# A change to a kernel

A Trainium2 kernel in Tile for eight cores. Each change is traced through the code before it is run; then its result is given, and at the end why.

## The inputs

From the reference program:

~~~python
D_MODEL = 2048
BATCH = 1
SEQ = 128
DEPTH = 1
DEC_BATCH = 1
DEC_SEQ = 128
PAST_LEN = 128
GRID_W = 64
EPS = 1e-6
D_FF = 4 * D_MODEL
HG_HEADS = 8
HG_DK = 128
HG_DV = 128
HG_F = HG_HEADS * HG_DK
HG_V = HG_HEADS * HG_DV
HG_CHUNK = 16
CM_GROUPS = 8
CM_GROUP_DIM = 128
CM_W = CM_GROUPS * CM_GROUP_DIM
CM_CHUNK = 128
GDN_HEADS = 8
GDN_DK = 128
GDN_DV = 128
GDN_K = GDN_HEADS * GDN_DK
GDN_V = GDN_HEADS * GDN_DV
GDN_QKV = 2 * GDN_K + GDN_V
GDN_CHUNK = 64
CONV_K = 3
IN_SIZES = (HG_F, HG_V, HG_V, HG_F, HG_F,
            CM_W, CM_W,
            GDN_QKV, GDN_V, 2 * GDN_HEADS, 2 * GDN_HEADS,
            3 * D_MODEL)
IN_DIM = sum(IN_SIZES)
kernel_name = 'hybrid_hgrn2_gmlp_gdn_diffusion_step'
_first_inputs = setup_float32
_narrow_inputs = setup_float32
~~~

The reference program's inputs, by name, type and shape, before any split over the cores:

~~~text
x_prompt: bfloat16 [1, 128, 2048]
x_sample: bfloat16 [1, 128, 2048]
c: bfloat16 [1, 2048]
state_hgrn: bfloat16 [1, 1, 2, 8, 128, 128]
state_gdn: bfloat16 [1, 1, 2, 8, 128, 128]
c_ctx: bfloat16 [2048]
norm1_g: bfloat16 [1, 2048]
norm2_g: bfloat16 [1, 2048]
w_mod: bfloat16 [1, 2048, 12288]
b_mod: bfloat16 [1, 12288]
w_in: bfloat16 [1, 2048, 17440]
hg_lb: bfloat16 [1, 2, 1024]
hg_onorm_g: bfloat16 [1, 128]
cm_vnorm_g: bfloat16 [1, 1024]
cm_ws: bfloat16 [1, 8, 128, 128]
cm_bs: bfloat16 [1, 8, 128]
gdn_conv: bfloat16 [1, 3, 3, 3072]
gdn_A_log: bfloat16 [1, 2, 8]
gdn_dt_bias: bfloat16 [1, 2, 8]
gdn_onorm_g: bfloat16 [1, 128]
w_br_hg: bfloat16 [1, 1024, 2048]
w_br_cm: bfloat16 [1, 1024, 2048]
w_br_gdn: bfloat16 [1, 1024, 2048]
w_out: bfloat16 [1, 2048, 2048]
w_ff1: bfloat16 [1, 2048, 8192]
w_ff2: bfloat16 [1, 8192, 2048]
final_g: bfloat16 [2048]
~~~

## The kernel

This version passes the check below. Parts that the changes do not touch are left out, as marked.

~~~python
import contextlib
import numpy as np
import ml_dtypes
from concourse import mybir
# ... lines 5 to 10 stand in the diff
AX = ("core_a", "core_b", "hbm")
EPS = 1e-6
SEC0 = 3072
DIR0 = (0, 1024, 2048)
# ... lines 15 to 20 stand in the diff
    return {
        "state_hgrn": (None, None, None, AX, None, None),
        "state_gdn": (None, None, None, AX, None, None),
        "norm1_g": (None, AX),
# ... lines 25 to 30 left out
        "w_br_hg": (None, None, AX),
        "w_br_cm": (None, None, AX),
        "w_br_gdn": (None, None, AX),
        "w_out": (None, None, AX),
# ... lines 35 to 38 left out
def _consts():
    i = np.arange(128)
    r, c = i[:, None], i[None, :]
    tri = np.stack([r >= c, r <= c, r < c, r > c, np.ones((128, 128), bool)], 1).astype(np.float32)
    lev = np.zeros((128, 2, 8, 128), np.float32)
    msk = np.zeros((128, 2, 8, 128), np.float32)
    for l in range(NL):
        h = 1 << l
        B = 2 * h
        mid = (i // B) * B + h
        late = i >= mid
        same = (r // B) == (c // B)
        m = mid[None, :]
        lt = late[None, :]
        lev[:, 0, l] = np.where(lt, (r >= m) & (r <= c), (r > c) & (r < m))
        lev[:, 1, l] = np.where(lt, (r >= m) & (r < c), (r >= c) & (r < m))
        msk[:, 0, l] = same & (~late)[:, None] & late[None, :]
        msk[:, 1, l] = same & late[:, None] & (~late)[None, :]
    lev[:, 0, 7] = r <= c
# ... lines 58 to 71 stand in the diff
    w_in = ins["w_in"][0]
    w_mod = ins["w_mod"][0]
    es = contextlib.ExitStack()
    with es:
        cp = es.enter_context(tc.sbuf_pool(name="cp", bufs=1))
        ar = es.enter_context(tc.sbuf_pool(name="ar", bufs=1))
        sp = es.enter_context(tc.sbuf_pool(name="sp", bufs=1))
        wk = es.enter_context(tc.sbuf_pool(name="wk", bufs=2))
        pF = es.enter_context(tc.psum_pool(name="pF", bufs=2))
        pG = es.enter_context(tc.psum_pool(name="pG", bufs=3))
        pH = es.enter_context(tc.psum_pool(name="pH", bufs=2))
        pC = es.enter_context(tc.psum_pool(name="pC", bufs=1))
        es.enter_context(tc.manual_schedule())
        def act(out, in_, f, **kw):
            return A.activation(out=out, in_=in_, func=f, **kw)
        def ag(o, i, **kw):
            with tc.collective(replica_groups=G8, shared_outs=[o], sems=1) as cc:
                (r,) = cc.sems
                n = cc.remote_dma_broadcast_einops(o, i, remote_sem=r, **kw)
                cc.wait_inc(r, n, acquire=[o])
        def bank(pool, dt=F32):
# ... lines 93 to 98 stand in the diff
        A.dma_start(out=vca[0:16, :], in_=ins["c_ctx"][:].rearrange("(k p) -> k p", p=128))
        A.dma_start(out=vca[16:32, :], in_=ins["c"][0].rearrange("(k p) -> k p", p=128))
        A.dma_start(out=idb[:], in_=d_id[:, :])
        xs = [ar.tile([128, 2048], BF, name="xs%d" % t, offset=65536 + 4096 * t) for t in range(2)]
        S.dma_start(out=xs[0][:], in_=ins["x_prompt"][0])
        S.dma_start(out=xs[1][:], in_=ins["x_sample"][0])
        pid = S.partition_id()
        vpid = V.partition_id()
        bm = ins["b_mod"][0].rearrange("(c d) -> c d", c=6)
        cw = ins["gdn_conv"][0].rearrange("a b c -> (a b) c")
        wmr = w_mod.rearrange("(k p) (c d) -> p k c d", p=128, c=6)
        wir = w_in.rearrange("(k p) c -> p k c", p=128)
# ... lines 111 to 136 stand in the diff
        wsr = sp.tile([128, 128], BF, name="wsr")
        P.dma_start(out=wsr[:], in_=ins["cm_ws"][0, 0])
        bsb = cp.tile([128, 128], BF, name="bsb")
        P.dma_start(out=bsb[:], in_=ins["cm_bs"][0, 0].partition_broadcast(128))
        fgb = cp.tile([128, 256], BF, name="fgb")
        P.dma_start(out=fgb[:], in_=ins["final_g"][:].partition_broadcast(128))
        sth = sp.tile([128, 2, 128], BF, name="sth")
        P.dma_start(out=sth[:], in_=ins["state_hgrn"][0, 0, :, 0].rearrange("d k v -> k d v"))
        stg = sp.tile([128, 2, 128], BF, name="stg")
# ... lines 146 to 151 stand in the diff
        cva = sp.tile([128, 32], F32, name="cva")
        V.tensor_copy(cva[:], psv[:, 0:32])
        cs = sp.tile([128, 16, 2], BF, name="cs")
        ce = sp.tile([128, 32], F32, name="ce")
        V.tensor_scalar(ce[:], cva[:], -60.0, None, op0=ALU.max)
        act(ce[:], ce[:], ACT.Exp, scale=-1.0)
        V.tensor_scalar(ce[:], ce[:], 1.0, None, op0=ALU.add)
# ... lines 159 to 162 left out
        xn = [ar.tile([128, 2048], BF, name="xn%d" % t, offset=73728 + 4096 * t) for t in range(2)]
        xT = ar.tile([128, 2, 16, 128], BF, name="xT", offset=81920)
        for t_ in range(2):
            act(xn[t_][:], xs[t_][:], ACT.Square, accum_out=ssx[:, t_:t_ + 1])
            act(rsx[:, t_:t_ + 1], ssx[:, t_:t_ + 1], ACT.Ln, scale=1.0 / 2048, bias=EPS)
            act(rsx[:, t_:t_ + 1], rsx[:, t_:t_ + 1], ACT.Exp, scale=-0.5)
            V.tensor_scalar(xn[t_][:], xs[t_][:], rsx[:, t_:t_ + 1], None, op0=ALU.mult)
            for k in range(0, 16, 4):
                ps = bank((pG, pH)[(k // 4) % 2], BF)
# ... lines 172 to 175 left out
        T.transpose(psv[:, 0:46], vcb[:], idb[0:46, 0:46])
        vec = cp.tile([128, 46], F32, name="vec")
        V.tensor_copy(vec[:], psv[:, 0:46])
        bmod = vec[:, 0:12].rearrange("p (t c) -> p t c", t=2)
        G_HG, G_GD, G_CM = vec[:, 16:17], vec[:, 17:18], vec[:, 18:19]
        dg = ar.tile([128, 27, 128], BF, name="dg", offset=98560)
        def mkdg(i, eng):
            eng.tensor_scalar(dg[:, i, :], idb[:], vec[:, 19 + i:20 + i], None, op0=ALU.mult)
        def modmm(ps, o, lhs, k):
            T.matmul(ps[:, o:o + 2], lhsT=lhs, rhs=cs[:, k, :], start=(k == 0), stop=(k == 15))
        psm_ = bank(pF)
        for q in range(4):
            for ct in range(2):
                for k in range(8):
                    o = ((q % 2) * 2 + ct) * 2
                    T.matmul(psm_[:, o:o + 2], lhsT=wmA[q][:, k, ct * 128:(ct + 1) * 128], rhs=cs[:, (q // 2) * 8 + k, :],
                             start=(q == 0 and ct == 0 and k == 0), stop=(q == 3 and ct == 1 and k == 7), skip_group_check=True)
        mA = sp.tile([128, 2, 2, 2], F32, name="mA")
        for ci in range(2):
            V.tensor_tensor(mA[:, ci], psm_[:, ci * 4:ci * 4 + 4].rearrange("p (c t) -> p c t", c=2),
# ... lines 196 to 207 stand in the diff
        for k in range(16):
            for t_ in range(2):
                sc = mgv[:, k // 2, 0, k % 2, t_:t_ + 1]
                sh = mgv[:, k // 2, 1, k % 2, t_:t_ + 1]
                if (k * 2 + t_) % 3 < 2:
                    V.tensor_scalar(hT[:, k, t_], xT[:, t_, k], sc, sh, op0=ALU.mult, op1=ALU.add)
                else:
# ... lines 215 to 248 stand in the diff
        for t_ in range(2):
            for k in range(16):
                T.matmul(psab[:, t_ * 32:t_ * 32 + 32], lhsT=hT[:, k, t_], rhs=wab[:, k, :], start=(k == 0), stop=(k == 15))
        ab = sp.tile([128, 2, 32], F32, name="ab")
        V.tensor_copy(ab[:].rearrange("p t c -> p (t c)"), psab[:, 0:64])
        y8 = sp.tile([128, 2, 2, 2], F32, name="y8")
        alog = cp.tile([128, 2, 2], F32, name="alog")
        for e in range(2):
            V.tensor_copy(alog[:, :, e], alogb[:, :, 1 - e])
            for kd_ in range(2):
                V.tensor_copy(y8[:, kd_, :, e:e + 1], ab[:, :, kd_ * 16 + (1 - e) * 8:kd_ * 16 + (1 - e) * 8 + 8][:, :, bass.ds(vpid, 1)])
        act(alog[:, 0, :], alog[:, 0, :], ACT.Exp)
        V.tensor_tensor(y8[:, 0], y8[:, 0], alog[:, 1, :].unsqueeze(1).to_broadcast([128, 2, 2]), op=ALU.add)
# ... lines 262 to 265 left out
        act(sp8[:], sp8[:], ACT.Exp)
        act(sp8[:], sp8[:], ACT.Ln, bias=1.0)
        V.scalar_tensor_tensor(sp8[:], y8f, 0.0, sp8[:], op0=ALU.max, op1=ALU.add)
        g4 = sp.tile([128, 2, 2], F32, name="g4")
        V.scalar_tensor_tensor(g4[:], sp8[:, 0:4].rearrange("p (t e) -> p t e", t=2), -1.0, alog[:, 0, :].unsqueeze(1).to_broadcast([128, 2, 2]), op0=ALU.mult, op1=ALU.mult)
# ... lines 271 to 275 left out
        SC0 = 8192
# ... lines 277 to 281 left out
        hqs = sp.tile([128, 256], BF, name="hqs")
# ... lines 283 to 294 left out
        act(kdl[:], kdl[:], ACT.Exp)
        nbe = sp.tile([128, 4], F32, name="nbe")
        act(nbe[:], gcs[:, 0:4], ACT.Exp)
        V.tensor_tensor(nbe[:], nbe[:], nbeta[:], op=ALU.mult)
        dTm = ar.tile([128, 4, 128], F32, name="dTm", offset=SC0 + 2048)
        dNm = ar.tile([128, 4, 128], F32, name="dNm", offset=SC0 + 4096)
# ... lines 301 to 304 left out
        act(eG[:].rearrange("p a b -> p (a b)"), psG[:, 256:512], ACT.Exp)
        act(dNm[:], dNm[:], ACT.Exp, scale=-1.0)
        act(dTm[:], dTm[:], ACT.Exp)
        for t_ in range(2):
# ... lines 309 to 335 stand in the diff
            ps = bank(pF)
            for ct in range(2):
                for k in range(16):
# ... lines 339 to 346 stand in the diff
            ps = bank(pF)
            for ct in range(2):
                for k in range(16):
                    modmm(ps, ct * 2, wmB[:, ci, k, ct * 128:(ct + 1) * 128], k)
                    if k % 2:
                        yield
            V.tensor_tensor(mB[:, ci], ps[:, 0:4].rearrange("p (c t) -> p c t", c=2),
                            bmod[:, :, 2 + ci].unsqueeze(2).to_broadcast([128, 2, 2]), op=ALU.add)
# ... lines 355 to 361 left out
                    todo.pop(0)
        def finish_group():
            if todo:
# ... lines 365 to 372 stand in the diff
            d_ = lambda a, b: dg[:, q * 9 + a * 3 + b, :]
            s2 = src[:, 128:256].rearrange("p (r c) -> p r c", r=2)
            o2 = ps[:, 128:256].rearrange("p (r c) -> p r c", r=2)
            mm.append((ps[:, 0:256], d_(1, 1), src))
            mm.append((ps[:, 1:128], d_(1, 0), src[:, 0:127]))
            mm.append((ps[:, 0:127], d_(1, 2), src[:, 1:128]))
            mm.append((o2[:, :, 1:64], d_(1, 0), s2[:, :, 0:63]))
            mm.append((o2[:, :, 0:63], d_(1, 2), s2[:, :, 1:64]))
            for (a, orow, irow) in ((0, 1, 0), (2, 0, 1)):
                mm.append((o2[:, orow, :], d_(a, 1), s2[:, irow, :]))
                mm.append((o2[:, orow, 1:64], d_(a, 0), s2[:, irow, 0:63]))
# ... lines 384 to 428 stand in the diff
        kdec = sp.tile([128, 2, 128], BF, name="kdec")
        qde = sp.tile([128, 2, 128], BF, name="qde")
        stt = sp.tile([128, 4, 128], BF, name="stt")
        og = [ar.tile([128, 8, 3, 128], BF, name="og%d" % t, offset=106752 + 6144 * t) for t in range(2)]
        om = [sp.tile([128, 3, 128], BF, name="om%d" % t) for t in range(2)]
        def bc2(ap):
            return ap.unsqueeze(1).to_broadcast([128, 2, 128])
        def gdn_prep():
            rq = ar.tile([128, 512], F32, name="rq", offset=SC0 + 15360)
            act(rq[:], psl[:], ACT.Ln, scale=0.25, bias=EPS)
            act(rq[:], rq[:], ACT.Exp, scale=-0.5)
            psvt = bank(pG, BF)
            for t_ in range(2):
                T.transpose(psvt[:, t_ * 128:(t_ + 1) * 128], s2t[:, 2, t_ * 128:(t_ + 1) * 128], idb[:])
            yield
            for q in (1, 0):
                V.scalar_tensor_tensor(qk[:, q].rearrange("p a b -> p (a b)"), rq[:, q * 256:(q + 1) * 256], 0.5 * (128 ** -0.5 if q == 0 else 1.0), s2t[:, q], op0=ALU.mult, op1=ALU.mult)
            yield
            psgr = bank(pG)
            for t_ in range(2):
                T.matmul(psgr[:, t_ * 128:(t_ + 1) * 128], lhsT=qk[:, 1, t_], rhs=qk[:, 1, t_], start=True, stop=True)
            for t_ in range(2):
                T.matmul(psgr[:, 256 + t_ * 128:256 + (t_ + 1) * 128], lhsT=qk[:, 1, t_], rhs=qk[:, 0, t_], start=True, stop=True)
            T.transpose(psvt[:, 256:384], qk[:, 1, 0], idb[:])
# ... lines 453 to 458 stand in the diff
            A.copy(AnT[:].rearrange("p a b -> p (a b)"), ps[:])
            yield
            for t_ in range(2):
                V.tensor_tensor(aT[:, 2 * t_:2 * t_ + 2], bc2(psgr[:, 256 + t_ * 128:256 + (t_ + 1) * 128]), dTm[:, 2 * t_:2 * t_ + 2], op=ALU.mult)
            yield
            for j in range(4):
                V.tensor_scalar(rhs[:, j], psvt[:, (j // 2) * 128:(j // 2 + 1) * 128], beta[:, j:j + 1], 0.5, op0=ALU.mult, op1=ALU.mult)
            for e in range(2):
                A.activation(out=kdec[:, e], in_=psvt[:, 256:384], func=ACT.Copy, scale=kdl[:, e:e + 1])
            yield
            psk = bank(pG)
            T.matmul(psk[:, 0:256], lhsT=qk[:, 1, 1], rhs=stg[:].rearrange("p a b -> p (a b)"), start=True, stop=True)
            for e in range(2):
                V.scalar_tensor_tensor(rhs[:, 2 + e], psk[:, (1 - e) * 128:(2 - e) * 128], nbe[:, 2 + e:3 + e], rhs[:, 2 + e], op0=ALU.mult, op1=ALU.add)
            for e in range(2):
                P.tensor_tensor(qde[:, e], qk[:, 0, 1], eG[:, e], op=ALU.mult)
            yield
        def norm_gate(po, w, out, pool):
            s_ = wk.tile([128, 128], BF, name="ngs")
            act(s_[:], po, ACT.Square)
            yield
            ps = bank(pool)
            T.matmul(ps[:, 0:128], lhsT=ones[:], rhs=s_[:], start=True, stop=True)
            r_ = wk.tile([128, 128], F32, name="ngr")
            act(r_[:], ps[:, 0:128], ACT.Ln, scale=1.0 / 128, bias=EPS)
            act(r_[:], r_[:], ACT.Exp, scale=-0.5)
            yield
            V.tensor_tensor(r_[:], r_[:], w, op=ALU.mult)
# ... lines 487 to 519 stand in the diff
            for e in range(2):
                T.matmul(psu[:, e * 128:(e + 1) * 128], lhsT=X[:, 0, e], rhs=rhs[:, 2 * t + e], start=True, stop=True)
            Us = sp.tile([128, 2, 128], BF, name="Us%d" % t)
            A.copy(Us[:].rearrange("p a b -> p (a b)"), psu[:, 0:256])
            yield
            pog = bank(pG)
# ... lines 526 to 531 left out
            else:
                for e in range(2):
                    T.matmul(pog[:, 128 + (1 - e) * 128:256 + (1 - e) * 128], lhsT=kdec[:, e], rhs=Us[:, e], start=True, stop=True)
                A.copy(stt[:, 2:4].rearrange("p a b -> p (a b)"), pog[:, 128:384])
            yield from norm_gate(o, wgo[:, t * 128:(t + 1) * 128], om[t][:, 2], pG)
        def cm():
            psm = bank(pC, BF)
            for t_ in range(2):
                T.transpose(psm[:, t_ * 128:(t_ + 1) * 128], vT[:, t_ * 128:(t_ + 1) * 128], idb[:])
            ssv = sp.tile([128, 2], F32, name="ssv")
            for t_ in range(2):
                junk = wk.tile([128, 128], BF, name="junk")
                act(junk[:], psm[:, t_ * 128:(t_ + 1) * 128], ACT.Square, accum_out=ssv[:, t_:t_ + 1])
            act(ssv[:], ssv[:], ACT.Ln, scale=1.0 / 128, bias=EPS)
            act(ssv[:], ssv[:], ACT.Exp, scale=-0.5)
            yield
            vh = sp.tile([128, 2, 128], BF, name="vh")
            for t_ in range(2):
                act(vh[:, t_], psm[:, t_ * 128:(t_ + 1) * 128], ACT.Copy, scale=ssv[:, t_:t_ + 1])
            yield
            pcm = bank(pC)
            for t_ in range(2):
                T.matmul(pcm[:, t_ * 128:(t_ + 1) * 128], lhsT=vh[:, t_], rhs=wsT[:], start=True, stop=True)
            scm = sp.tile([128, 2, 128], F32, name="scm")
            V.scalar_tensor_tensor(scm[:], pcm[:, 0:256].rearrange("p (t c) -> p t c", t=2), G_CM, bc2(bsb[:]), op0=ALU.mult, op1=ALU.add)
            yield
            for t_ in range(2):
                P.tensor_tensor(om[t_][:, 1], scm[:, t_], uT[:, t_ * 128:(t_ + 1) * 128], op=ALU.mult)
            yield
        lfs, Es = {}, {}
        def hgrn_prep(t):
            pz = bank(pH, BF)
            for d in range(2):
                T.transpose(pz[:, d * 128:(d + 1) * 128], za[:, d, t * 128:(t + 1) * 128], idb[:])
            zt = wk.tile([128, 256], BF, name="zt")
            lt = ar.tile([128, 256], F32, name="lt%d" % t, offset=SC0 + 17408 + 1024 * t)
            A.copy(zt[:], pz[:, 0:256])
            yield
            V.scalar_tensor_tensor(lt[:], zt[:], -1.0, zt[:], op0=ALU.mult, op1=ALU.min)
            act(lt[:], lt[:], ACT.Exp)
            act(lt[:], lt[:], ACT.Ln, bias=1.0)
            yield
            lf = sp.tile([128, 2, 128], BF, name="lf%d" % t)
            lff = lf[:].rearrange("p a b -> p (a b)")
            V.scalar_tensor_tensor(lff, zt[:], 0.0, lt[:], op0=ALU.min, op1=ALU.subtract)
            lfs[t] = lf
            if t == 0:
                lmz = sp.tile([128, 2, 128], F32, name="lmz")
                P.tensor_tensor(lmz[:].rearrange("p a b -> p (a b)"), lff, zt[:], op=ALU.subtract)
            yield
            if t == 0:
                pe_ = bank(pH)
                for d in range(2):
                    T.matmul(pe_[:, d * 128:(d + 1) * 128], lhsT=slb[:, 1 - d], rhs=lf[:, d], start=True, stop=True)
                V.tensor_tensor(lmz[:].rearrange("p a b -> p (a b)"), lmz[:].rearrange("p a b -> p (a b)"), pe_[:, 0:256], op=ALU.add)
                hke = sp.tile([128, 2, 128], BF, name="hke")
                act(hke[:], lmz[:], ACT.Exp)
                yield
                psS2 = bank(pH)
                for d in range(2):
                    T.matmul(psS2[:, d * 128:(d + 1) * 128], lhsT=hke[:, d], rhs=vt[:, 0], start=True, stop=True)
                A.copy(stt[:, 0:2].rearrange("p a b -> p (a b)"), psS2[:, 0:256])
                yield
        def hgrn(t):
# ... lines 596 to 609 left out
            for d in range(2):
# ... lines 611 to 621 left out
                for h_ in range(2):
# ... lines 623 to 629 left out
                    V.tensor_tensor(SM[:, 4 * h_:4 * h_ + 4], ps[:].rearrange("p (a b) -> p a b", a=4), cmsk[:, d, 4 * h_:4 * h_ + 4], op=ALU.mult)
                    yield
                for l in range(8):
                    T.matmul(o, lhsT=vt[:, t], rhs=SM[:, l], start=(d == 0 and l == 0), stop=(d == 1 and l == 7 and t == 0))
# ... lines 634 to 636 left out
            yield from norm_gate(o, who[:, t * 128:(t + 1) * 128], om[t][:, 0], pH)
        def rr(gens, n):
            gens = list(gens)
            while gens:
                for g in list(gens):
                    try:
                        next(g)
# ... lines 644 to 676 stand in the diff
        cnt = [0]
        def nb(dt=F32):
            cnt[0] += 1
            return bank(rot[cnt[0] % 3], dt)
        st = [dict(), dict()]
        def br(t):
            mrb = sp.tile([128, 2, 128], BF, name="mrb%d" % t)
            acc = sp.tile([128, 2, 128], F32, name="acc%d" % t)
            for n, q in enumerate((1, 0, 2)):
                ps = nb()
                for ct in range(2):
                    for k in range(8):
                        T.matmul(ps[:, ct * 128:ct * 128 + 128], lhsT=wbr[:, q, k, ct * 128:(ct + 1) * 128], rhs=og[t][:, k, q], start=(k == 0), stop=(k == 7))
# ... lines 690 to 692 left out
                else:
                    tm = wk.tile([128, 2, 128], F32, name="tm")
# ... lines 695 to 700 left out
        def wout(t):
# ... lines 702 to 711 left out
            for ct in range(2):
                V.scalar_tensor_tensor(x1[:, ct], pso[:, ct * 128:ct * 128 + 128], mB[:, 0, ct, t:t + 1], xrT[:, t, ct], op0=ALU.mult, op1=ALU.add)
                V.tensor_scalar(up[:, ct, 0:128], x1[:, ct], s2c[:, ct, t:t + 1], None, op0=ALU.mult)
            act(sq1[:], x1[:], ACT.Square)
            ps = nb()
            for ct in range(2):
                T.matmul(ps[:, 0:128], lhsT=ones[:], rhs=sq1[:, ct], start=(ct == 0), stop=(ct == 1))
            ssp = sp.tile([1, 128], F32, name="ssp%d" % t)
            A.copy(ssp[:], ps[0:1, 0:128])
            ug = ar.tile([128, 8, 258], BF, name="ug%d" % t, offset=65536 + 8192 + 4128 * t)
            ssg = sp.tile([8, 128], F32, name="ssg%d" % t)
            with tc.collective(replica_groups=G8, shared_outs=[ug[:], ssg[:]], sems=2) as cc:
                n0 = cc.remote_dma_broadcast_einops(ug[:], up[:].rearrange("p a b -> p (a b)"), remote_sem=cc.sems[0], repeat="R p f -> S p R f")
                n1 = cc.remote_dma_broadcast_einops(ssg[:], ssp[:], remote_sem=cc.sems[1], repeat="R p f -> S (R p) f")
                cc.wait_inc(cc.sems[0], n0, acquire=[ug[:]])
                cc.wait_inc(cc.sems[1], n1, acquire=[ssg[:]])
            st[t].update(x1=x1, ug=ug, ssg=ssg)
        def ff1(t):
            ug = st[t]["ug"]
            ff = ar.tile([128, 8, 128], BF, name="ff%d" % t, offset=127232 + 2048 * t)
            rs2 = sp.tile([128, 128], F32, name="rs2%d" % t)
# ... lines 733 to 739 stand in the diff
                    act(rs2[:], psr[:, 0:128], ACT.Ln, scale=1.0 / 2048, bias=EPS)
                    act(rs2[:], rs2[:], ACT.Exp, scale=-0.5)
                b2 = wk.tile([128, 1], F32, name="b2")
                V.tensor_copy(b2[:], ps[:, 128:129])
                t1 = wk.tile([128, 128], F32, name="ft")
                V.tensor_tensor(t1[:], ps[:, 0:128], rs2[:], op=ALU.mult)
                act(t1[:], t1[:], ACT.Relu, bias=b2[:])
                act(ff[:, f], t1[:], ACT.Square)
                yield
            st[t]["ff"] = ff
        def ff2(t):
            ff = st[t]["ff"]
            pf = ar.tile([128, 8, 256], BF, name="pf%d" % t, offset=119040 + 4096 * t)
            for s_ in range(0, 8, 2):
                ps = nb()
                for i in range(2):
                    for ct in range(2):
                        for k in range(8):
                            T.matmul(ps[:, (i * 2 + ct) * 128:(i * 2 + ct + 1) * 128], lhsT=w2[:, k, (s_ + i) * 256 + ct * 128:(s_ + i) * 256 + (ct + 1) * 128], rhs=ff[:, k], start=(k == 0), stop=(k == 7))
# ... lines 759 to 763 left out
        def fin1(t):
# ... lines 765 to 781 left out
            with tc.collective(replica_groups=G8, shared_outs=[yg[:], sgg[:]], sems=2) as cc:
                n1 = cc.remote_dma_broadcast_einops(sgg[:], ssf[:], remote_sem=cc.sems[1], repeat="R p f -> S p (R f)")
                n0 = cc.remote_dma_broadcast_einops(yg[:], pay[:], remote_sem=cc.sems[0], repeat="R p f -> S p R f")
# ... lines 785 to 828 left out
def _chain(g, mk):
    yield from g
    yield from mk()
~~~

## The check

Each version is built for the chip and then run in the instruction-level simulator with its race detector on. The run must end, and the outputs must be finite and agree with the reference within bounds. A version can fail by a data race, a semaphore race, a deadlock, NaN or inf, wrong values, a read of memory that it has not written, or a refusal by the build. The simulator fills memory that was never written with NaN and refuses most reads of bytes that still belong to an earlier tile. Tile gives a tile its slot at its first write; tiles of one tag take their slots in the order in which the code first writes them, while other ready work may be reordered; a deadlock over slots is found when the kernel is built.

## Change 1, to the kernel above

~~~diff
--- before.py
+++ after.py
@@ -5,6 +5,7 @@
 import concourse.bass as bass
 BF = mybir.dt.bfloat16
 F32 = mybir.dt.float32
+F8 = mybir.dt.uint8
 ACT = mybir.ActivationFunctionType
 ALU = mybir.AluOpType
 G8 = [list(range(8))]
@@ -15,6 +16,7 @@
 AB0 = 11264
 GT0 = 11296
 NL = 7
+DEPTH = 3
 LNEXP = "natural_log_exp_and_others"
 GELUT = "gelu_and_others"
 def input_shard_spec():
@@ -58,14 +60,17 @@
     lev[:, 1, 7] = r >= c
     msk[:, 0, 7] = r == c
     msk[:, 1, 7] = r == c
-    return tri, lev, msk
+    mski = msk[:, :, 0:7] + msk[:, :, 7:8]
+    return tri, lev, msk, mski
 def kernel(tc, ins, outs):
     nc = tc.nc
-    tri, lev, msk = _consts()
+    tri, lev, msk, mski = _consts()
     bf = ml_dtypes.bfloat16
     d_f32 = nc.inline_tensor(tri, name="cst_f32")
-    d_lev = nc.inline_tensor(lev.astype(bf), name="cst_lev")
-    d_msk = nc.inline_tensor(msk.astype(bf), name="cst_msk")
+    f8 = np.uint8
+    d_lev = nc.inline_tensor(lev.astype(f8), name="cst_lev")
+    d_msk = nc.inline_tensor(msk.astype(f8), name="cst_msk")
+    d_mski = nc.inline_tensor(mski.astype(f8), name="cst_mski")
     d_id = nc.inline_tensor(np.eye(128).astype(bf), name="cst_id")
     d_idf = nc.inline_tensor(np.eye(128).astype(np.float32), name="cst_idf")
     V, A, T, P, S = nc.vector, nc.scalar, nc.tensor, nc.gpsimd, nc.sync
@@ -93,6 +98,16 @@
             return pool.tile([128, 512], dt, name="b" + pool.name if dt == F32 else "t" + pool.name, tag="bank_" + pool.name)
         def fl(ap, pat):
             return ap.rearrange(pat)
+        lds = []
+        def after(inst, other):
+            tc.add_manual_dep(inst.ins, other.ins.name, mybir.DependencyInfo(mybir.DependencyClass.Sync, mybir.DependencyReason.DATA), reason="load order")
+        def ld(out, in_, gate=None):
+            i = S.dma_start(out=out, in_=in_)
+            if len(lds) >= DEPTH:
+                after(i, lds[-DEPTH])
+            if gate is not None:
+                after(i, gate)
+            lds.append(i)
         idb = cp.tile([128, 128], BF, name="idb")
         vca = cp.tile([32, 128], BF, name="vca")
         vcb = cp.tile([46, 128], BF, name="vcb")
@@ -111,26 +126,26 @@
         wmA = [ar.tile([128, 8, 256], BF, name="wmA%d" % q, offset=32768 + 4096 * q) for q in range(4)]
         for q in range(4):
             S.dma_start(out=wmA[q][:], in_=wmr[:, 8 * (q // 2):8 * (q // 2) + 8, q % 2, bass.ds(pid * 256, 256)])
-            if q == 0:
+            if q == 1:
                 for t_ in range(2):
                     S.dma_start(out=vcb[6 * t_:6 + 6 * t_, :], in_=bm[:, bass.ds(pid * 256 + t_ * 128, 128)])
-                for j in range(3):
-                    S.dma_start(out=vcb[19 + 9 * j:28 + 9 * j, :], in_=cw[:, bass.ds(pid * 128 + j * 1024, 128)])
+        for j in range(3):
+            S.dma_start(out=vcb[19 + 9 * j:28 + 9 * j, :], in_=cw[:, bass.ds(pid * 128 + j * 1024, 128)])
         for o, n, w in ((12, "norm1_g", 2), (14, "norm2_g", 2)):
-            A.dma_start(out=vcb[o:o + w, :], in_=ins[n][0].rearrange("(k p) -> k p", p=128))
+            P.dma_start(out=vcb[o:o + w, :], in_=ins[n][0].rearrange("(k p) -> k p", p=128))
         for o, n in ((16, "hg_onorm_g"), (17, "gdn_onorm_g"), (18, "cm_vnorm_g")):
-            A.dma_start(out=vcb[o:o + 1, :], in_=ins[n][:, :])
+            P.dma_start(out=vcb[o:o + 1, :], in_=ins[n][:, :])
         wab = sp.tile([128, 16, 32], BF, name="wab")
         S.dma_start(out=wab[:], in_=wir[:, :, AB0:AB0 + 32])
-        wsec = [ar.tile([128, 4, 1024], BF, name="wsec%d" % q, offset=8192 * q) for q in range(4)]
-        for q in range(4):
-            S.dma_start(out=wsec[q][:], in_=wir[:, 4 * q:4 * q + 4, bass.ds(SEC0 + pid * 1024, 1024)])
+        wsec = [ar.tile([128, 2, 1024], BF, name="wsec%d" % q, offset=4096 * q) for q in range(8)]
+        def ldsec(q, gate=None):
+            ld(wsec[q][:], wir[:, 2 * q:2 * q + 2, bass.ds(SEC0 + pid * 1024, 1024)], gate)
+        ldsec(0)
+        ldsec(1)
         wdir = ar.tile([128, 3, 16, 128], BF, name="wdir", offset=106752)
-        for q in range(3):
-            S.dma_start(out=wdir[:, q], in_=wir[:, :, bass.ds(DIR0[q] + pid * 128, 128)])
+        def lddir(q, gate=None):
+            ld(wdir[:, q], wir[:, :, bass.ds(DIR0[q] + pid * 128, 128)], gate)
         xsl = sp.tile([128, 2, 256], BF, name="xsl")
-        S.dma_start(out=xsl[:, 0, :], in_=ins["x_prompt"][0][:, bass.ds(pid * 256, 256)])
-        S.dma_start(out=xsl[:, 1, :], in_=ins["x_sample"][0][:, bass.ds(pid * 256, 256)])
         alogb = cp.tile([128, 2, 2], BF, name="alogb")
         P.dma_start(out=alogb[:, 0, :], in_=ins["gdn_A_log"][0].rearrange("d o -> o d").partition_broadcast(128).rearrange("p o d -> p (o d)"))
         P.dma_start(out=alogb[:, 1, :], in_=ins["gdn_dt_bias"][0].rearrange("d o -> o d").partition_broadcast(128).rearrange("p o d -> p (o d)"))
@@ -146,6 +161,8 @@
         P.dma_start(out=stg[:], in_=ins["state_gdn"][0, 0, :, 0].rearrange("d k v -> k d v"))
         ones = cp.tile([128, 128], BF, name="ones")
         V.memset(ones[:], 1.0)
+        c80 = cp.tile([128, 1], F32, name="c80")
+        V.memset(c80[:], 80.0)
         A.preload_act_table_set(LNEXP)
         psv = bank(pG, BF)
         T.transpose(psv[:, 0:32], vca[:], idb[0:32, 0:32])
@@ -196,12 +213,13 @@
                             bmod[:, :, ci].unsqueeze(2).to_broadcast([128, 2, 2]), op=ALU.add)
         mpay = sp.tile([128, 2, 2, 2], F32, name="mpay")
         V.scalar_tensor_tensor(mpay[:, 0], mA[:, 1], 1.0, vec[:, 12:14].unsqueeze(2).to_broadcast([128, 2, 2]), op0=ALU.add, op1=ALU.mult)
-        V.tensor_copy(mpay[:, 1], mA[:, 0])
+        mp_ = V.tensor_copy(mpay[:, 1], mA[:, 0])
         mgat = sp.tile([128, 8, 8], F32, name="mgat")
-        for i in range(6):
-            mkdg(i, P)
         ag(mgat[:], mpay[:].rearrange("p a b c -> p (a b c)"), repeat="R p f -> S p R f")
-        for i in range(6, 27):
+        for q in range(2, 8):
+            ldsec(q, mp_)
+        lddir(0)
+        for i in range(14):
             mkdg(i, P)
         mgv = mgat[:].rearrange("p r (a c t) -> p r a c t", a=2, c=2)
         hT = ar.tile([128, 16, 2, 128], BF, name="hT", offset=90368)
@@ -215,34 +233,46 @@
                     act(hT[:, k, t_], xT[:, t_, k], ACT.Identity, scale=sc, bias=sh)
         def hk(k):
             return hT[:, k].rearrange("p t c -> p (t c)")
-        wgt = ar.tile([128, 3, 16, 256], BF, name="wgt", offset=65536)
-        for q in range(3):
-            S.dma_start(out=wgt[:, q], in_=wir[:, :, bass.ds(GT0 + q * 2048 + pid * 256, 256)])
+        for i in range(14, 27):
+            mkdg(i, V)
         cf = cp.tile([128, 5, 128], F32, name="cf")
         A.dma_start(out=cf[:], in_=d_f32[:, :, :])
         ULe, SLe, ONEF = cf[:, 0:2, :], cf[:, 2:4, :], cf[:, 4, :]
+        clev8 = ar.tile([128, 2, 8, 128], F8, name="clev8", offset=49152)
         clev = cp.tile([128, 2, 8, 128], BF, name="clev")
-        A.dma_start(out=clev[:], in_=d_lev[:, :, :, :])
-        cmsk = cp.tile([128, 2, 8, 128], BF, name="cmsk")
+        A.dma_start(out=clev8[:], in_=d_lev[:, :, :, :])
+        cmsk = cp.tile([128, 2, 8, 128], F8, name="cmsk")
         A.dma_start(out=cmsk[:], in_=d_msk[:, :, :, :])
+        cmski = cp.tile([128, 2, 7, 128], F8, name="cmski")
+        A.dma_start(out=cmski[:], in_=d_mski[:, :, :, :])
         idf = cp.tile([128, 128], F32, name="idf")
         A.dma_start(out=idf[:], in_=d_idf[:, :])
-        wbr = ar.tile([128, 3, 8, 256], BF, name="wbr", offset=127232)
-        for q, n in enumerate(("w_br_hg", "w_br_cm", "w_br_gdn")):
-            S.dma_start(out=wbr[:, q], in_=ins[n][0].rearrange("(k p) c -> p k c", p=128))
-        wmB = ar.tile([128, 4, 16, 256], BF, name="wmB", offset=32768)
-        for c_ in range(4):
-            S.dma_start(out=wmB[:, c_], in_=wmr[:, :, 2 + c_, bass.ds(pid * 256, 256)])
+        A.copy(clev[:].rearrange("p a b c -> p (a b c)"), clev8[:].rearrange("p a b c -> p (a b c)"))
         pss = [bank(pF), bank(pF), bank(pH), bank(pH)]
         for k in range(16):
             for i in range(8):
-                T.matmul(pss[i // 2][:, (i % 2) * 256:(i % 2) * 256 + 256], lhsT=wsec[k // 4][:, k % 4, i * 128:(i + 1) * 128], rhs=hk(k),
+                T.matmul(pss[i // 2][:, (i % 2) * 256:(i % 2) * 256 + 256], lhsT=wsec[k // 2][:, k % 2, i * 128:(i + 1) * 128], rhs=hk(k),
                          start=(k == 0 and i % 2 == 0), stop=(k == 15 and i % 2 == 1), skip_group_check=True)
         zs = ar.tile([128, 8, 256], BF, name="zs", offset=119040)
         for i in range(4):
-            (V.tensor_copy if i % 2 == 0 else A.copy)(zs[:, 2 * i:2 * i + 2].rearrange("p a b -> p (a b)"), pss[i][:])
+            ze = (V.tensor_copy if i % 2 == 0 else A.copy)(zs[:, 2 * i:2 * i + 2].rearrange("p a b -> p (a b)"), pss[i][:])
         za = ar.tile([128, 8, 256], BF, name="za", offset=123136)
         ag(za[:], zs[:], rearrange="R p S f -> S p R f")
+        lddir(1, ze)
+        lddir(2, ze)
+        S.dma_start(out=xsl[:, 0, :], in_=ins["x_prompt"][0][:, bass.ds(pid * 256, 256)])
+        S.dma_start(out=xsl[:, 1, :], in_=ins["x_sample"][0][:, bass.ds(pid * 256, 256)])
+        wgt = ar.tile([128, 3, 16, 256], BF, name="wgt", offset=65536)
+        for q in range(3):
+            for h_ in range(2):
+                ld(wgt[:, q, 8 * h_:8 * h_ + 8], wir[:, 8 * h_:8 * h_ + 8, bass.ds(GT0 + q * 2048 + pid * 256, 256)])
+        wbr = ar.tile([128, 3, 8, 256], BF, name="wbr", offset=127232)
+        for q, n in enumerate(("w_br_hg", "w_br_cm", "w_br_gdn")):
+            ld(wbr[:, q], ins[n][0].rearrange("(k p) c -> p k c", p=128))
+        wmB = ar.tile([128, 4, 16, 256], BF, name="wmB", offset=32768)
+        for c_ in range(4):
+            for h_ in range(2):
+                ld(wmB[:, c_, 8 * h_:8 * h_ + 8], wmr[:, 8 * h_:8 * h_ + 8, 2 + c_, bass.ds(pid * 256, 256)])
         slb = cp.tile([128, 2, 128], BF, name="slb")
         P.tensor_copy(slb[:], SLe)
         psab = bank(pG)
@@ -309,27 +339,6 @@
             P.tensor_tensor(dTm[:, 2 * t_:2 * t_ + 2], dTm[:, 2 * t_:2 * t_ + 2], ULe, op=ALU.mult)
         for j in range(4):
             V.scalar_tensor_tensor(dNm[:, j], dNm[:, j], nbeta[:, j:j + 1], SLe[:, j % 2, :], op0=ALU.mult, op1=ALU.mult)
-        hi = bank(pF)
-        for t_ in range(2):
-            for k in range(16):
-                T.matmul(hi[:, t_ * 128:(t_ + 1) * 128], lhsT=hT[:, k, t_], rhs=wdir[:, 1, k, :], start=(k == 0), stop=(k == 15))
-        vt = sp.tile([128, 2, 128], BF, name="vt")
-        V.tensor_copy(vt[:].rearrange("p a b -> p (a b)"), hi[:, 0:256])
-        hgo = bank(pF)
-        for k in range(16):
-            T.matmul(hgo[:, 0:256], lhsT=wdir[:, 2, k, :], rhs=hk(k), start=(k == 0), stop=(k == 15))
-        hgs = sp.tile([128, 256], BF, name="hgs")
-        A.copy(hgs[:], hgo[:, 0:256])
-        xrT = sp.tile([128, 2, 2, 128], BF, name="xrT")
-        ps = bank(pC, BF)
-        for ct in range(2):
-            for t_ in range(2):
-                T.transpose(ps[:, (t_ * 2 + ct) * 128:(t_ * 2 + ct + 1) * 128], xsl[:, t_, ct * 128:(ct + 1) * 128], idb[:])
-        A.copy(xrT[:].rearrange("p a b c -> p (a b c)"), ps[:])
-        wsT = sp.tile([128, 128], BF, name="wsT")
-        ps = bank(pC, BF)
-        T.transpose(ps[:, 0:128], wsr[:], idb[:])
-        A.copy(wsT[:], ps[:, 0:128])
         sig = sp.tile([128, 3, 2, 2, 128], BF, name="sig")
         mB = sp.tile([128, 4, 2, 2], F32, name="mB")
         def gates(q):
@@ -339,8 +348,8 @@
                     T.matmul(ps[:, ct * 256:ct * 256 + 256], lhsT=wgt[:, q, k, ct * 128:(ct + 1) * 128], rhs=hk(k), start=(k == 0), stop=(k == 15))
                     yield
             r = ar.tile([128, 512], F32, name="sgr%d" % q, offset=SC0 + 20480)
-            V.tensor_scalar(r[:], ps[:], -80.0, None, op0=ALU.max)
-            act(r[:], r[:], ACT.Exp, scale=-1.0)
+            act(r[:], ps[:], ACT.Relu, bias=c80[:])
+            act(r[:], r[:], ACT.Exp, scale=-1.0, bias=c80[:])
             act(r[:], r[:], ACT.Ln, bias=1.0)
             act(sig[:, q].rearrange("p a b c -> p (a b c)"), r[:], ACT.Exp, scale=-1.0)
         def modB(ci):
@@ -365,8 +374,11 @@
                 for _ in todo[0]:
                     pass
                 todo.pop(0)
-        y = []
-        for q in range(3):
+        vt = sp.tile([128, 2, 128], BF, name="vt")
+        xrT = sp.tile([128, 2, 2, 128], BF, name="xrT")
+        wsT = sp.tile([128, 128], BF, name="wsT")
+        y = [None] * 3
+        for q in (1, 0, 2):
             src = za[:, 4 + q, :]
             ps = bank(pG)
             mm = []
@@ -384,45 +396,45 @@
                 mm.append((o2[:, orow, 0:63], d_(a, 2), s2[:, irow, 1:64]))
             for n, (o, l, r) in enumerate(mm):
                 T.matmul(o, lhsT=l, rhs=r, start=(n == 0), stop=(n == len(mm) - 1), skip_group_check=True)
-            y.append(ps)
+            y[q] = ps
         wo = ar.tile([128, 16, 256], BF, name="wo", offset=98560)
-        S.dma_start(out=wo[:], in_=ins["w_out"][0].rearrange("(k p) c -> p k c", p=128))
+        for h_ in range(2):
+            ld(wo[:, 8 * h_:8 * h_ + 8], ins["w_out"][0].rearrange("(k p) c -> p k c", p=128)[:, 8 * h_:8 * h_ + 8])
+        qd = sp.tile([128, 256], BF, name="qd")
+        who = sp.tile([128, 256], BF, name="who")
+        wgo = sp.tile([128, 256], BF, name="wgo")
+        uT = sp.tile([128, 256], BF, name="uT")
+        vT = sp.tile([128, 256], BF, name="vT")
+        def tgate(src, n):
+            t1 = ar.tile([128, 256], F32, name="t1%d" % n, offset=SC0 + 12288 + 1024 * n)
+            act(t1[:], src, ACT.Tanh, scale=0.5)
+            return t1
         A.preload_act_table_set(GELUT)
-        thz = ar.tile([128, 512], F32, name="thz", offset=SC0 + 6144)
-        act(thz[:], za[:, 0:2].rearrange("p a b -> p (a b)"), ACT.Tanh, scale=0.5)
-        kd = sp.tile([128, 2, 256], BF, name="kd")
+        tq = tgate(hqs[:], 0)
+        act(vT[:], za[:, 3, :], ACT.Gelu)
+        act(uT[:], za[:, 2, :], ACT.Gelu)
+        tg = tgate(za[:, 7, :], 2)
         s2t = sp.tile([128, 3, 256], BF, name="s2t")
-        for q in range(3):
+        sq = sp.tile([128, 512], BF, name="sq")
+        psl = bank(pC)
+        for q in (1, 0, 2):
             th = ar.tile([128, 256], F32, name="th%d" % q, offset=SC0 + 10240 + 1024 * (q % 2))
             act(th[:], y[q][:, 0:256], ACT.Tanh, scale=0.5)
             V.scalar_tensor_tensor(s2t[:, q], th[:], 1.0, y[q][:, 0:256], op0=ALU.add, op1=ALU.mult)
-            if q == 1:
-                sq = sp.tile([128, 512], BF, name="sq")
-                V.tensor_tensor(sq[:], s2t[:, 0:2].rearrange("p a b -> p (a b)"), s2t[:, 0:2].rearrange("p a b -> p (a b)"), op=ALU.mult)
-        psl = bank(pC)
-        T.matmul(psl[:], lhsT=ones[:], rhs=sq[:], start=True, stop=True)
-        uT = sp.tile([128, 256], BF, name="uT")
-        vT = sp.tile([128, 256], BF, name="vT")
-        act(vT[:], za[:, 3, :], ACT.Gelu)
-        def silu_gate(src, gcol, out, n):
-            t1 = ar.tile([128, 256], F32, name="t1%d" % n, offset=SC0 + 12288 + 1024 * n)
-            act(t1[:], src, ACT.Tanh, scale=0.5)
-            return t1
-        qd = sp.tile([128, 256], BF, name="qd")
-        who = sp.tile([128, 256], BF, name="who")
-        wgo = sp.tile([128, 256], BF, name="wgo")
-        sg = [silu_gate(hqs[:], None, qd, 0), silu_gate(hgs[:], G_HG, who, 1), silu_gate(za[:, 7, :], G_GD, wgo, 2)]
-        act(uT[:], za[:, 2, :], ACT.Gelu)
+            if q < 2:
+                V.tensor_tensor(sq[:, q * 256:q * 256 + 256], s2t[:, q], s2t[:, q], op=ALU.mult)
+                T.matmul(psl[:, q * 256:q * 256 + 256], lhsT=ones[:], rhs=sq[:, q * 256:q * 256 + 256], start=True, stop=True)
+        thz = ar.tile([128, 512], F32, name="thz", offset=SC0 + 6144)
+        act(thz[:], za[:, 0:2].rearrange("p a b -> p (a b)"), ACT.Tanh, scale=0.5)
         A.preload_act_table_set(LNEXP)
-        def post_silu(t1, src, gcol, out):
-            if gcol is None:
-                V.tensor_scalar(t1[:], t1[:], 0.5, 0.5, op0=ALU.mult, op1=ALU.add)
-                V.tensor_tensor(out, t1[:], src, op=ALU.mult)
-            else:
-                P.tensor_scalar(t1[:], t1[:], 0.5, 0.5, op0=ALU.mult, op1=ALU.add)
-                V.scalar_tensor_tensor(out, t1[:], gcol, src, op0=ALU.mult, op1=ALU.mult)
+        kd = sp.tile([128, 2, 256], BF, name="kd")
+        V.tensor_scalar(tq[:], tq[:], 0.5, 0.5, op0=ALU.mult, op1=ALU.add)
+        V.tensor_tensor(qd[:], tq[:], hqs[:], op=ALU.mult)
+        V.tensor_scalar(kd[:].rearrange("p a b -> p (a b)"), thz[:], -0.5, 0.5, op0=ALU.mult, op1=ALU.add)
+        P.tensor_scalar(tg[:], tg[:], 0.5, 0.5, op0=ALU.mult, op1=ALU.add)
         qk = sp.tile([128, 2, 2, 128], BF, name="qk")
         An = sp.tile([128, 4, 128], BF, name="An")
+        h_gates = {}
         aT = sp.tile([128, 4, 128], BF, name="aT")
         AnT = sp.tile([128, 4, 128], BF, name="AnT")
         rhs = sp.tile([128, 4, 128], BF, name="rhs")
@@ -453,6 +465,7 @@
             yield
             for t_ in range(2):
                 V.tensor_tensor(An[:, 2 * t_:2 * t_ + 2], bc2(psgr[:, t_ * 128:(t_ + 1) * 128]), dNm[:, 2 * t_:2 * t_ + 2], op=ALU.mult)
+                V.tensor_tensor(An[:, 2 * t_:2 * t_ + 2], An[:, 2 * t_:2 * t_ + 2], bc2(idb[:]), op=ALU.add)
             ps = bank(pG, BF)
             for j in range(4):
                 T.transpose(ps[:, j * 128:(j + 1) * 128], An[:, j], idb[:])
@@ -487,33 +500,26 @@
             V.tensor_tensor(out, po, r_[:], op=ALU.mult)
             yield
         def gdn(t):
-            X = wk.tile([128, 2, 2, 128], BF, name="TX")
-            idbb = bc2(idb[:])
-            V.tensor_tensor(X[:, 1], An[:, 2 * t:2 * t + 2], cmsk[:, :, 0], op=ALU.mult)
+            X = wk.tile([128, 2, 2, 128], BF, name="TX%d" % t)
+            V.tensor_tensor(X[:, 1], An[:, 2 * t:2 * t + 2], cmski[:, :, 0], op=ALU.mult)
             for e in range(2):
-                V.tensor_tensor(X[:, 0, e], AnT[:, 2 * t + e], cmsk[:, 1 - e, 0], op=ALU.mult)
-            V.tensor_tensor(X[:].rearrange("p a b c -> p (a b) c"), X[:].rearrange("p a b c -> p (a b) c"), idb[:].unsqueeze(1).to_broadcast([128, 4, 128]), op=ALU.add)
+                V.tensor_tensor(X[:, 0, e], AnT[:, 2 * t + e], cmski[:, 1 - e, 0], op=ALU.mult)
             yield
             for l in range(1, NL):
                 pp = bank(pG)
                 for e in range(2):
                     T.matmul(pp[:, e * 128:(e + 1) * 128], lhsT=AnT[:, 2 * t + e], rhs=X[:, 1, e], start=True, stop=True)
-                Pm = wk.tile([128, 2, 128], BF, name="Pm")
-                V.tensor_tensor(Pm[:], pp[:, 0:256].rearrange("p (t c) -> p t c", t=2), cmsk[:, :, l], op=ALU.mult)
+                Pm = wk.tile([128, 2, 128], BF, name="Pm%d" % t)
+                V.tensor_tensor(Pm[:], pp[:, 0:256].rearrange("p (t c) -> p t c", t=2), cmski[:, :, l], op=ALU.mult)
                 yield
                 pt = bank(pG)
+                n = 256 if l == NL - 1 else 512
                 for e in range(2):
-                    o = pt[:, e * 128:(e + 1) * 128]
-                    T.matmul(o, lhsT=idb[:], rhs=X[:, 0, e], start=True, stop=False)
-                    T.matmul(o, lhsT=Pm[:, e], rhs=X[:, 0, e], start=False, stop=True)
-                n = 256
-                if l < NL - 1:
-                    n = 512
+                    T.matmul(pt[:, e * 128:(e + 1) * 128], lhsT=Pm[:, e], rhs=X[:, 0, e], start=True, stop=True)
+                if n == 512:
                     for e in range(2):
-                        o = pt[:, 256 + e * 128:256 + (e + 1) * 128]
-                        T.matmul(o, lhsT=X[:, 0, e], rhs=idb[:], start=True, stop=False)
-                        T.matmul(o, lhsT=X[:, 0, e], rhs=Pm[:, e], start=False, stop=True)
-                X = wk.tile([128, 2, 2, 128], BF, name="TX")
+                        T.matmul(pt[:, 256 + e * 128:256 + (e + 1) * 128], lhsT=X[:, 0, e], rhs=Pm[:, e], start=True, stop=True)
+                X = wk.tile([128, 2, 2, 128], BF, name="TX%d" % t)
                 A.copy(X[:].rearrange("p a b c -> p (a b c)")[:, 0:n], pt[:, 0:n])
                 yield
             psu = bank(pG)
@@ -644,33 +650,54 @@
                         fill(n)
                     except StopIteration:
                         gens.remove(g)
-        def silu_chain():
-            yield
-            V.tensor_scalar(kd[:].rearrange("p a b -> p (a b)"), thz[:], -0.5, 0.5, op0=ALU.mult, op1=ALU.add)
-            yield
-            post_silu(sg[0], hqs[:], None, qd[:])
-            yield
-            post_silu(sg[1], hgs[:], G_HG, who[:])
-            yield
-            post_silu(sg[2], za[:, 7, :], G_GD, wgo[:])
-        rr([gdn_prep(), hgrn_prep(0), silu_chain(), cm()], 3)
-        rr([gdn(0), hgrn(0)], 2)
-        ag(og[0][:], om[0][:], repeat="R p q t -> S p R q t")
-        rr([gdn(1), _chain(hgrn_prep(1), lambda: hgrn(1))], 2)
+        def late():
+            V.scalar_tensor_tensor(wgo[:], tg[:], G_GD, za[:, 7, :], op0=ALU.mult, op1=ALU.mult)
+            yield
+            hi = bank(pF)
+            for t_ in range(2):
+                for k in range(16):
+                    T.matmul(hi[:, t_ * 128:(t_ + 1) * 128], lhsT=hT[:, k, t_], rhs=wdir[:, 1, k, :], start=(k == 0), stop=(k == 15))
+                V.tensor_copy(vt[:].rearrange("p a b -> p (a b)"), hi[:, 0:256])
+            yield
+            hgo = bank(pF)
+            for k in range(16):
+                T.matmul(hgo[:, 0:256], lhsT=wdir[:, 2, k, :], rhs=hk(k), start=(k == 0), stop=(k == 15))
+            hgs = sp.tile([128, 256], BF, name="hgs")
+            A.copy(hgs[:], hgo[:, 0:256])
+            sh = ar.tile([128, 256], F32, name="t11", offset=SC0 + 13312)
+            V.tensor_scalar(sh[:], hgo[:, 0:256], -80.0, None, op0=ALU.max)
+            act(sh[:], sh[:], ACT.Exp, scale=-1.0)
+            act(sh[:], sh[:], ACT.Ln, bias=1.0)
+            act(sh[:], sh[:], ACT.Exp, scale=-1.0)
+            yield
+            V.scalar_tensor_tensor(who[:], sh[:], G_HG, hgs[:], op0=ALU.mult, op1=ALU.mult)
+            yield
+            ps = bank(pC, BF)
+            for ct in range(2):
+                for t_ in range(2):
+                    T.transpose(ps[:, (t_ * 2 + ct) * 128:(t_ * 2 + ct + 1) * 128], xsl[:, t_, ct * 128:(ct + 1) * 128], idb[:])
+            A.copy(xrT[:].rearrange("p a b c -> p (a b c)"), ps[:])
+            ps = bank(pC, BF)
+            T.transpose(ps[:, 0:128], wsr[:], idb[:])
+            A.copy(wsT[:], ps[:, 0:128])
+            yield
+        rr([gdn_prep(), hgrn_prep(0), late(), _chain(cm(), lambda: hgrn_prep(1))], 2)
+        rr([gdn(0), gdn(1), _chain(hgrn(0), lambda: hgrn(1))], 1)
         while todo:
             finish_group()
+        ag(og[0][:], om[0][:], repeat="R p q t -> S p R q t")
         ag(og[1][:], om[1][:], repeat="R p q t -> S p R q t")
-        w1 = [ar.tile([128, 4, 1024], BF, name="w1%d" % q, offset=8192 * q) for q in range(4)]
+        w1 = [ar.tile([128, 2, 1024], BF, name="w1%d" % q, offset=4096 * q) for q in range(8)]
         w1r = ins["w_ff1"][0].rearrange("(k p) c -> p k c", p=128)
-        for q in range(4):
-            S.dma_start(out=w1[q][:], in_=w1r[:, 4 * q:4 * q + 4, :])
+        for q in range(8):
+            ld(w1[q][:], w1r[:, 2 * q:2 * q + 2, :])
         todo = [modB(ci) for ci in range(4)]
         while todo:
             finish_group()
         w2 = ar.tile([128, 8, 2048], BF, name="w2", offset=32768)
         w2r = ins["w_ff2"][0].rearrange("(k p) c -> p k c", p=128)
-        for q in range(4):
-            S.dma_start(out=w2[:, 2 * q:2 * q + 2, :], in_=w2r[:, 2 * q:2 * q + 2, :])
+        for q in range(8):
+            ld(w2[:, q], w2r[:, q])
         s2c = sp.tile([128, 2, 2], F32, name="s2c")
         V.scalar_tensor_tensor(s2c[:], mB[:, 2], 1.0, vec[:, 14:16].unsqueeze(2).to_broadcast([128, 2, 2]), op0=ALU.add, op1=ALU.mult)
         rot = [pF, pH, pG]
@@ -733,7 +760,7 @@
             for f in range(8):
                 ps = nb()
                 for k in range(16):
-                    T.matmul(ps[:, 0:129], lhsT=w1[k // 4][:, k % 4, f * 128:(f + 1) * 128], rhs=ug[:, k // 2, (k % 2) * 129:(k % 2) * 129 + 129], start=(k == 0), stop=(k == 15))
+                    T.matmul(ps[:, 0:129], lhsT=w1[k // 2][:, k % 2, f * 128:(f + 1) * 128], rhs=ug[:, k // 2, (k % 2) * 129:(k % 2) * 129 + 129], start=(k == 0), stop=(k == 15))
                 if f == 0:
                     psr = bank(pC)
                     T.matmul(psr[:, 0:128], lhsT=cf[0:8, 4, :], rhs=st[t]["ssg"][:], start=True, stop=True)
~~~

### Trace

1. The diff in order.
 - Constants: `F8` is `uint8`, and `mski` = `msk` levels 0-6 plus the identity. Among the new tensors are `cst_mski`, tile `cmski`, and staging tile `clev8` in `ar` at 49152.
 - Loads: `ld` chains S-queue DMAs at depth 3, with an optional gate. `wsec` becomes eight tiles of 4096 bytes, as does `w1`. `wgt`, `wmB`, `wo` and `w2` load in halves or slices. `xsl`, `wgt`, `wbr` and `wmB` load after `ag(za)`.
 - `vcb`: the small loads change engine and place.
 - `dg`: entries 0-13 on P, 14-26 on V.
 - Direct projections `vt`, `hgs` and the transposes for `xrT`, `wsT` leave the straight-line code for `late()`. `hi` and `hgo` use tag `bank_pF`; the two transposes use `bank_pC`.
 - Gates: clamp through Relu with bias `c80`.
 - Conv: order (1, 0, 2), with `psl` built in two column halves.
 - `gdn`: the identity is folded into `An` and the masks. Tags are now per `t`.
 - Schedule: `rr([gdn_prep(), hgrn_prep(0), late(), _chain(cm(), ...)], 2)`, then one `rr` of both `gdn` and both `hgrn`; `ag(og[0])` comes later.

2. Is the 8-bit mask data exact? `lev`, `msk` and `mski` hold only 0 and 1, because the level masks are off-diagonal. `clev8` is 2*8*128 = 2048 bytes at 49152..51200; `wmA[3]` ends at 32768+16384 = 49152, so they touch without overlap. `A.dma_start(out=clev8[:]...)` writes before `A.copy(clev..., clev8...)` reads. No dtype cast occurs in the DMA, and the engine copy converts. `wmB` covers 32768..65536 and is written later in code, after that read. This closes.

3. Do the `wsec` indices still match? k=0 gives tile 0 row 0; k=7 gives `wsec[3][:, 1]`, loaded from `2*3+1` = 7; k=15 gives `wsec[7][:, 1]`, from 15. Tiles 0 and 1 are loaded first, and 2..7 by the loop `range(2, 8)`. `w1` uses the same arithmetic. All slices exist.

4. Can the depth gates form a cycle? `after(i, lds[-DEPTH])` always points to an earlier load, and `mp_` and `ze` are issued before their dependants. `mp_` depends on `wmA` and `vec`, whose loads stand ahead in the S queue. `lddir(1, ze)` waits for copies fed by `wsec`, also ahead. No backward edge appears.

5. Is `vcb` complete before its transpose? Rows 0-11 come from `bm`, 12-18 from P, and 19-45 from `cw`: 46 rows, all issued ahead of `T.transpose(psv[:, 0:46], vcb[:]...)`. The mover changes, the bytes do not.

6. Does the folded identity keep the inverse? `An` becomes A+I, with A strictly triangular through `SLe`. Level 0: (A+I) times (mask+I) is A*mask+I, as before. Level l: `pp` = (A+I)X1. X1 has no level-l block yet, so the off-diagonal part kept by the mask is A*X1, and the diagonal of a product of unit triangular matrices is 1. Hence `Pm` = I + old `Pm`. Then `Pm`^T X0 equals X0 plus the old term, and X0^T `Pm` equals X1 plus X1 times the old `Pm`. At l=6 only 256 columns are written and copied. The algebra holds.

7. Are the gates equal? Relu(x+80) = max(x,-80)+80, and exp(-r+80) = exp(-max(x,-80)). `c80` is set by `V.memset`. Equal up to rounding.

8. Is `psl` whole when read? q=1 writes columns 256:512, q=0 writes 0:256, and q=2 is skipped by `if q < 2`. `gdn_prep` reads all 512 afterwards. Closed.

9. Does `hi` in `late()` get read only after it is written? The lines are `for t_ in range(2):`, inside it `for k in range(16):` with the matmul, and then, at the indent of `for k`, `V.tensor_copy(vt[:].rearrange("p a b -> p (a b)"), hi[:, 0:256])`. The copy is therefore in the body of the `t_` loop. Trip t_=0: sixteen matmuls write `hi[:, 0:128]`, then the copy reads columns 0:256. Columns 128:256 of this fresh `bank(pF)` tile have no writer yet; the bank last belonged to an earlier `pF` tile. Trip t_=1 writes 128:256 and copies again, which would repair `vt` in value. The first copy still reads 128 fp32 columns this tile never received. The removed version had the copy after both trips.

10. Who writes `wsT` before `cm()` reads it? Assuming one `next` per generator per round, as `rr` shows, `late()` does round 1 `wgo`; round 2 `hi`; round 3 `hgo` and `sh`; round 4 `who`; round 5 `xrT` and then `A.copy(wsT[:], ps[:, 0:128])`. `cm()` does round 1 `psm` and `ssv`; round 2 `vh`; round 3 `T.matmul(pcm..., rhs=wsT[:])`. Within round 3 `late()` has reached only its third yield. The only printed writer of `wsT` is traced two rounds after this read. The before version wrote `wsT` in straight-line code ahead of the generators. This is a second read of unwritten memory, with no earlier write for a wait to be built on.

11. Other consumers in `late()`: `hgrn_prep(0)` reads `vt[:, 0]` in round 5, after round 2. `who`, `wgo` and `xrT` are used in the second `rr` or later. `og` overlaps `wdir` at 106752, but its first write is `ag(og[0]...)`, after `late()` has finished. `wo` takes the place of `dg` after every conv matmul is issued. These close.

12. Weighing: the arithmetic and load chaining look sound. Two reads come before their writers on every schedule: columns 128:256 of `hi` in round 2, and `wsT` in round 3. Both are reads of bytes that the tile never received, which the simulator refuses. The `hi` read is traced first. A build complaint over the `wsT` read is a lesser possibility. The forecast is a failure by reading unwritten memory.

Verdict before the run: it reads memory that it has not written, or goes out of bounds (chance of passing: 4 in 100).

### Result

The version read memory that it had not written, or went out of bounds.

~~~text
concourse.bass_interp.WorkerFailure: Worker process crashed during simulation: 1 (exit code 1), 2 (exit code 1), 3 (exit code 1), 4 (exit code 1), 5 (exit code 1), 6 (exit code 1), 7 (exit code 1), 8 (exit code 1)
Worker 1 raised RuntimeError: Attempt to read data for psum tensor bpF_835 (id: 28) accessed memory that's potentially conflicting with
- bpF_644 (line 98, id: 17)
(The other workers' errors are in this exception's `raised`, and on stderr.)
~~~

## Trying a fix

Step 9 found it: bpF_835 is `hi`, and trip `t_ == 0` copies columns 128:256, still owned by bpF_644, likely an earlier `pF` accumulator. The copy belongs after both trips. Step 10's slip also needs mending: `wsT` written before `cm()` reads it, outside `psm`'s life in `pC`.

~~~diff
--- before.py
+++ after.py
@@ -652,4 +652,7 @@
                         gens.remove(g)
         def late():
+            ps = bank(pC, BF)
+            T.transpose(ps[:, 0:128], wsr[:], idb[:])
+            A.copy(wsT[:], ps[:, 0:128])
             V.scalar_tensor_tensor(wgo[:], tg[:], G_GD, za[:, 7, :], op0=ALU.mult, op1=ALU.mult)
             yield
@@ -658,5 +661,5 @@
                 for k in range(16):
                     T.matmul(hi[:, t_ * 128:(t_ + 1) * 128], lhsT=hT[:, k, t_], rhs=wdir[:, 1, k, :], start=(k == 0), stop=(k == 15))
-                V.tensor_copy(vt[:].rearrange("p a b -> p (a b)"), hi[:, 0:256])
+            V.tensor_copy(vt[:].rearrange("p a b -> p (a b)"), hi[:, 0:256])
             yield
             hgo = bank(pF)
@@ -678,7 +681,4 @@
                     T.transpose(ps[:, (t_ * 2 + ct) * 128:(t_ * 2 + ct + 1) * 128], xsl[:, t_, ct * 128:(ct + 1) * 128], idb[:])
             A.copy(xrT[:].rearrange("p a b c -> p (a b c)"), ps[:])
-            ps = bank(pC, BF)
-            T.transpose(ps[:, 0:128], wsr[:], idb[:])
-            A.copy(wsT[:], ps[:, 0:128])
             yield
         rr([gdn_prep(), hgrn_prep(0), late(), _chain(cm(), lambda: hgrn_prep(1))], 2)
~~~

Both halves of `hi` are written before its one copy, and `wsT` exists two rounds before `cm()` uses it. In the single `pC` slot the order becomes `psl`, read by `gdn_prep()` first, then the `wsT` transpose, `psm`, `pcm` and `xrT`; each is consumed before the next is written. No tile is added. The remaining risk is a fault in left-out lines that the crash hid. Chance of passing: 86 in 100.

The patched version passed the check.

The run confirms that both mends together, in three hunks, pass this check; neither was tested alone, so it does not show what the unmended `wsT` read would have brought, and the patched version was not run on a chip. The patch cures the fault: the copy runs once, after both trips. It keeps `late()`, giving up only `wsT`'s place in round 5; straight-line code ahead of the first write of `psl` could also hold that transpose. Between that write and `rr` it could not stand with its `A.copy`, because `pC` has one slot, `psl` holds it until `gdn_prep()` reads it, and under `manual_schedule()` that read would stand behind the copy on ACT.

## Why change 1 failed

The rule is the checker's: most reads of bytes that still belong to an earlier tile are refused, as this one is, even where a later copy would repair the value. Before the change, that copy stood after both loops, and `wsT` was filled ahead of every generator.

On a chip the premature copy would put stale values into `vt[:, 1]`, and the second trip's copy would overwrite them before any reader traced in the code, so this access alone is harmless there (not run). The `wsT` fault would harm a chip, since `cm()` multiplies by bytes nothing has written (not run).

The trace in hindsight. The forecast was right, for the right cause. Step 9 decided it and named the former owner as an earlier `pF` tile, as the message does. Step 10 found a real second fault; the patched version does not have it. One clause of step 4 is false: the loads behind `vec` do not all stand in the S queue, since rows 12 to 18 of `vcb` are loaded by P, as step 5 says. Those P loads are issued before `mp_` and carry no gate, so the finding of no cycle stands. The result settles that the partly unwritten `hi` tile is refused; it says nothing of what the simulator makes of `wsT`, because the run stopped earlier.

To carry over. When straight-line PSUM fills and their evacuation are moved into a generator, recheck that each copy comes after the fill of every column that it reads, and count rounds between each moved writer and every generator that reads its tile.
